# A change to a kernel

A Trainium2 kernel in raw Bass. Each change is traced through the code before it is run; then its result is given, and at the end why.

## The inputs

From the reference program:

~~~python
D_MODEL = 1024
BATCH = 1
SEQ = 256
DEPTH = 2
N_EVEN = (DEPTH + 1) // 2
N_ODD = DEPTH // 2
NORM_EPS = 1e-6
D_FF = 2816
CONV_WIDTH = D_MODEL // 2
CONV_GROUPS = 8
CONV_TAPS = 3
RWKV_WIDTH = D_MODEL - CONV_WIDTH
RWKV_HEAD = 64
RWKV_HEADS = RWKV_WIDTH // RWKV_HEAD
DECAY_RANK = 32
ICLR_RANK = 32
GATE_RANK = 96
RWKV_GN_EPS = 64e-5
RWKV_SHIFT_COLS = 3 * RWKV_WIDTH + DECAY_RANK + ICLR_RANK + GATE_RANK
EVEN_IN = 3 * CONV_WIDTH + RWKV_SHIFT_COLS
_RWKV_SPLITS = (RWKV_WIDTH, 2 * RWKV_WIDTH, 3 * RWKV_WIDTH,
                3 * RWKV_WIDTH + DECAY_RANK, 3 * RWKV_WIDTH + DECAY_RANK + ICLR_RANK)
MLA_HEADS = 8
Q_RANK = 384
KV_RANK = 256
NOPE_DIM = 128
ROPE_DIM = 64
V_DIM = 128
QK_DIM = NOPE_DIM + ROPE_DIM
ODD_IN = Q_RANK + KV_RANK + ROPE_DIM
ROPE_THETA = 10000.0
Q_BLOCK = 128
ATTN_SCALE = QK_DIM ** -0.5
N_MIXERS = 3
REL_BUCKETS = 32
REL_EXACT = REL_BUCKETS // 2
REL_MAX_DIST = 128
ATTN_HEADS = 16
HEAD_DIM = D_MODEL // ATTN_HEADS
CMP_STRIDE = 16
def setup_inputs(seed=0):
    out = dict(first_inputs(seed))
    for name, value in second_inputs(seed + 1).items():
        if name != "x":
            out[name + "_2"] = value
    return out
def setup_inputs(seed=0):
    import zlib
    import numpy as np
    out = dict(_drawn_inputs(seed))
    spreads = {}
    factors = {'rwkv_w_up': 3.251,
     'rwkv_k_k': 5.017,
     'rwkv_k_a': 8.0,
     'rwkv_ln_w': 8.0,
     'rwkv_ln_b': 6.703,
     'mla_q_a_norm': 8.0,
     'mla_kv_a_norm': 8.0,
     'mla_q_norm': 8.0,
     'mla_k_norm': 8.0,
     'nsa_cmp_pos_2': 3.92,
     'hgrn_norm_gain_2': 8.0,
     'hgrn_lb_2': 2.912}
    for name, (base, spread) in spreads.items():
        noise = np.random.default_rng([zlib.crc32(name.encode()), seed]).standard_normal(out[name].shape)
        drawn = base * np.exp(spread * noise) if base else spread * noise
        out[name] = __import__('jax').numpy.asarray(drawn.astype(out[name].dtype))
    for name, factor in factors.items():
        out[name] = (out[name] * factor).astype(out[name].dtype)
    return out
~~~

## The kernel

This version passes the check below. Parts that the changes do not touch are left out, as marked.

~~~python
from contextlib import ExitStack
import math
import numpy as np
import concourse.bass as bass
from concourse import mybir
ALU = mybir.AluOpType
ACT = mybir.ActivationFunctionType
AX = mybir.AxisListType
F32 = mybir.dt.float32
F32R = mybir.dt.float32r
I32 = mybir.dt.int32
U32 = mybir.dt.uint32
P = 128
T = 256
NT = T // P
D = 1024
KC = D // P
FF = 2816
FT = FF // P
HALF = 512
# ... lines 21 to 26 left out
def build_program(nc, a, out, stop=None, start=None):
    ctx = ExitStack()
    with ctx:
# ... lines 30 to 40 left out
        xn = sb("xn", [P, NT, D])
        act_hi = sb("act_hi", [P, KC, T], F32R)
        act_lo = sb("act_lo", [P, KC, T], F32R)
# ... lines 44 to 49 left out
        ident = sb("ident", [P, P])
# ... lines 51 to 56 left out
        neg_half = sb("neg_half", [P, T])
        arena = sb("arena", [P, ARENA])
        block_ones = sb("block_ones", [P, P])
# ... lines 60 to 62 left out
        small = sb("small", [P, 256])
        bank = [ctx.enter_context(nc.psum_tensor(f"bank{i}", [P, HALF], F32)) for i in range(8)]
# ... lines 65 to 76 left out
        pe_done = sem("pe_done")
        act_done = sem("act_done")
        dve_done = sem("dve_done")
        pool_done = sem("pool_done")
# ... lines 81 to 86 left out
        block = ctx.enter_context(nc.Block())
# ... lines 88 to 93 left out
        chain = {"pe": 0, "act": 0, "dve": 0, "pool": 0}
        npt = [0]
        def done(kind, ins):
            chain[kind] += 1
            ins.then_inc(done_of[kind], 1)
            return chain[kind]
        def V(dve, ins):
            dve.wait_ge(dve_done, done("dve", ins))
        def A(act, ins):
            act.wait_ge(act_done, done("act", ins))
        def G(pool, ins):
            pool.wait_ge(pool_done, done("pool", ins))
        def end_phase():
# ... lines 107 to 109 left out
            def _(pe):
                pe.drain().then_inc(phase_done, 1)
                pe.wait_ge(phase_done, n)
            @block.scalar
            def _(act):
                act.drain().then_inc(phase_done, 1)
                act.wait_ge(phase_done, n)
            @block.vector
            def _(dve):
                dve.drain().then_inc(phase_done, 1)
                dve.wait_ge(phase_done, n)
            @block.gpsimd
            def _(pool):
                pool.drain().then_inc(phase_done, 1)
                pool.wait_ge(phase_done, n)
        prime = sb("prime", [P, 1])
        @block.vector
        def _(dve):
            dve.memset(prime[:, :], 0.0).then_inc(a_lo_done, 2)
            dve.memset(neg_half[:, :], -0.5).then_inc(b_lo_done, 2)
        @block.gpsimd
        def _(pool):
            pool.nop().then_inc(a_used, 2)
            pool.nop().then_inc(b_used, 2)
            pool.nop().then_inc(h_done, 2)
            pool.nop().then_inc(pt_read, 2)
# ... lines 136 to 138 left out
        def param(name, src, n, width=P, tile=0):
# ... lines 140 to 174 left out
        def _(dve):
            dve.memset(tab[32:33, :], -1e30).then_inc(bias_in, 1)
        @block.scalar
        def _(act):
            act.dma_start(tab[0:32, :], a["rel_bias_2"]).then_inc(p_loaded, 16)
            act.dma_start(onehot[:, :], a["c_onehot"]).then_inc(p_loaded, 16)
            act.dma_start(seen[:, :], a["c_seen"]).then_inc(p_loaded, 16)
# ... lines 182 to 185 left out
        def _(pool):
            pool.memset(prow[:, :, :], 0.0).then_inc(prow_zero, 1)
        @block.scalar
        def _(act):
            act.dma_start(ident[:, :], a["c_ident"]).then_inc(p_loaded, 16)
# ... lines 191 to 205 left out
        def _(dve):
            dve.wait_ge(pcol_in, 1)
            dve.tensor_copy(pcol[:, :, :], bank[0][:, 0:3 * P].rearrange("p (a b) -> p a b", a=3)
                            ).then_inc(pcol_done, 1)
        @block.vector
        def _(dve):
            dve.wait_ge(bias_done, 1)
            dve.tensor_scalar(bias_row[:, :], bank[1][0:16, 0:384], 8.0, None, ALU.mult).then_inc(bias_done, 1)
        @block.scalar
        def _(act):
            act.wait_ge(bias_done, 2)
            act.dma_start(bass.AP(scratch, 0, [[P * 512, 16], [513, P], [1, 384]]),
                          bias_row[:, :].unsqueeze(1).to_broadcast((16, P, 384))).then_inc(bias_stored, 16)
        x_loaded = sem("x_loaded")
        @block.sync
        def _(sp):
            sp.dma_start(x[:, :, :], a["x"][0].rearrange("(t p) d -> p t d", p=P)).then_inc(x_loaded, 16)
        @block.scalar
        def _(act):
            act.wait_ge(pcol_done, 1)
            act.wait_ge(x_loaded, 16)
        @block.gpsimd
        def _(pool):
            pool.wait_ge(x_loaded, 16)
# ... lines 230 to 236 left out
        def hi_pair(act, i, s, AW, A0):
# ... lines 238 to 240 left out
            act.activation(hi_a[:, slot, :, :], raw_a[:, slot, :, :], ACT.Copy).then_inc(a_hi_done, 1)
        def lo_pair(dve, i, s, A0):
            slot = (A0 + s) % 2
            dve.wait_ge(a_hi_done, i * 2 + (A0 + s + 1))
            dve.tensor_tensor(lo_a[:, slot, :, :], raw_a[:, slot, :, :], hi_a[:, slot, :, :].bitcast(F32),
                              ALU.subtract).then_inc(a_lo_done, 1)
# ... lines 247 to 254 left out
        def _(act):
            hi_pair(act, 0, 0, (0, 0), 0)
        @block.vector
        def _(dve):
            lo_pair(dve, 0, 0, 0)
# ... lines 260 to 341 left out
            def _(act):
                for s in range(npairs):
                    hi_pair(act, 0, s + 1, AW, A0)
            @block.vector
            def _(dve):
                for s in range(npairs):
                    lo_pair(dve, 0, s + 1, A0)
# ... lines 349 to 367 left out
        def split_act(src, k0, n, ready_dve):
            box = []
            @block.scalar
            def _(act):
                act.wait_ge(dve_done, ready_dve)
                box.append(done("act", act.activation(act_hi[:, k0:k0 + n, :], src, ACT.Copy)))
            @block.vector
            def _(dve):
                dve.wait_ge(act_done, box[0])
                dve.tensor_tensor(act_lo[:, k0:k0 + n, :], src, act_hi[:, k0:k0 + n, :].bitcast(F32), ALU.subtract)
        def out_proj(w, scale):
            update_x(a_used, proj_rows(w, KC, D), scale)
        def update_x(used, ready, scale):
            @block.vector
            def _(dve):
                dve.wait_ge(used, ready)
                if x_free[0]:
                    dve.wait_ge(pool_done, x_free[0])
# ... lines 386 to 399 left out
        def pe_transposes(src, nk, waits=()):
# ... lines 401 to 403 left out
            def _(pe):
                for t, ws in enumerate(waits):
# ... lines 406 to 415 left out
        def transpose_split(src, gain, nk=KC, dst0=0, waits=(), barrier=True):
            base = pe_transposes(src, nk, waits)
            @block.scalar
            def _(act):
                for k in range(nk):
                    act.wait_ge(xpose_done, base + min(nk, 2 * (k // 2) + 2))
                    act.activation(act_hi[:, dst0 + k, :], view(k), ACT.Copy,
                                   scale=gain(k) if gain else 1.0).then_inc(xhi_done, 1)
# ... lines 424 to 432 left out
        def rms_norm_to_act(layer, which, barrier=False):
            sq, ms, rs, xs = [0, 0], [0, 0], [0, 0], [0, 0]
# ... lines 435 to 442 left out
            def _(dve):
                for t in range(NT):
                    dve.wait_ge(act_done, sq[t])
                    ms[t] = done("dve", dve.tensor_scalar(ssq[:, t:t + 1], ssq[:, t:t + 1], 1.0 / D, RMS_EPS,
                                                          ALU.mult, ALU.add))
            inverse_root(ms, rs)
            @block.vector
            def _(dve):
                dve.wait_ge(pool_done, rs[0])
                xs[0] = done("dve", dve.tensor_scalar(xn[:, 0, :], x[:, 0, :], rstd[:, 0:1], None, ALU.mult))
            @block.scalar
            def _(act):
                act.wait_ge(pool_done, rs[1])
                xs[1] = done("act", act.activation(xn[:, 1, :], x[:, 1, :], ACT.Copy, scale=rstd[:, 1:2]))
# ... lines 457 to 466 left out
        def layer_norm(layer, which, last=False):
            counts["ln"] += 1
            n = counts["ln"]
            ms, rs, xs = [0, 0], [0, 0], [0, 0]
            free = x_free[0]
            @block.gpsimd
            def _(pool):
                if n > 1:
                    pool.wait_ge(pool_done, free)
# ... lines 476 to 491 left out
            def _(dve):
                for t in range(NT):
                    dve.wait_ge(pool_done, rs[t])
# ... lines 495 to 505 left out
            if last:
                @block.vector
                def _(dve):
                    dve.wait_ge(pool_done, x_free[0])
                    dve.tensor_tensor(x[:, :, :], x[:, :, :], ln_b[:, :].unsqueeze(1).to_broadcast((P, NT, D)), ALU.add)
# ... lines 511 to 523 left out
            def _(dve):
                for k in range(0, KC, 2):
# ... lines 526 to 529 left out
                    dve.tensor_tensor(act_lo[:, two, :], ln_t[:, two, :], act_hi[:, two, :].bitcast(F32),
                                      ALU.subtract).then_inc(xlo_done, 2)
        ln_t = arena[:, 0:KC * T].rearrange("p (k t) -> p k t", k=KC)
        def ffn(w_gate, w_up, w_down, scale, last_ffn=False):
# ... lines 534 to 555 left out
            def act_tile(act, i, s):
# ... lines 557 to 559 left out
                act.activation(hi_b[:, slot, :], raw_b[:, slot, :], ACT.Copy).then_inc(b_hi_done, 1)
# ... lines 561 to 574 left out
            def dve_tile(dve, i, s):
                slot = (B0 + s) % 2
                dve.wait_ge(b_hi_done, i * 2 + (B0 + s + 1))
                dve.tensor_tensor(lo_b[:, slot, :], raw_b[:, slot, :], hi_b[:, slot, :].bitcast(F32),
                                  ALU.subtract).then_inc(b_lo_done, 1)
# ... lines 580 to 650 left out
        def flat(ap):
            return ap.rearrange("p a b -> p (a b)")
        def conv_rwkv():
# ... lines 654 to 658 left out
            ar = piece(live, 4, 2, 2 * P)
            bt = piece(live + 2048, 4, T)
            kt = piece(live + 3072, 4, T)
            gate = piece(live + 4096, 4, T)
            vtok = piece(live + 5120, 2, HALF)
            bonus = piece(live + 6144, 4, T)
# ... lines 665 to 667 left out
            kk = bktok.rearrange("p a b -> p (a b)").rearrange("p (a t) -> p a t", a=4)
# ... lines 669 to 671 left out
            w_small = xn[:, 0, :]
            small_loaded = sem("small_loaded")
            @block.gpsimd
            def _(pool):
                pool.dma_start(w_small[0:32, 0:512], a["rwkv_w_up"][0]).then_inc(small_loaded, 16)
                pool.dma_start(w_small[32:64, 0:512], a["rwkv_a_up"][0]).then_inc(small_loaded, 16)
                pool.dma_start(w_small[0:96, 512:1024], a["rwkv_g_up"][0]).then_inc(small_loaded, 16)
# ... lines 679 to 683 left out
            def mix(dve, lo, hi):
                V(dve, dve.tensor_tensor(mx[:, lo:hi, :], pT[:, 12 + lo:12 + hi, 1:PITCH - 1],
                                         pT[:, 12 + lo:12 + hi, 2:PITCH], ALU.subtract))
                for i in range(lo, hi):
                    mu = pc("mu", i) if i < 12 else pc(("mu_wa", "mu_g")[i - 12])
# ... lines 689 to 697 left out
            def _(act):
                act.wait_ge(dve_done, m["mix", 12])
                act.activation(dwa[0:32, :], dwa[0:32, :], ACT.Tanh)
                m["tanh"] = done("act", act.activation(dg[0:96, :], dg[0:96, :], ACT.Tanh, scale=0.5))
# ... lines 702 to 724 left out
            def _(pe):
                pe.wait_ge(small_loaded, 48)
                pe.wait_ge(dve_done, m["dg"])
                for i in range(4):
                    o = slice((i % 2) * T, (i % 2) * T + T)
                    c = slice(i * P, i * P + P)
                    pe.matmul(bank[i // 2][:, o], w_small[0:32, c], dwa[0:32, :], start=True, stop=True)
                    pe.matmul(bank[2 + i // 2][:, o], w_small[32:64, c], dwa[32:64, :], start=True, stop=True)
                    ins = pe.matmul(bank[6 + i // 2][:, o], w_small[0:96, 512 + i * P:512 + i * P + P], dg[0:96, :],
# ... lines 734 to 736 left out
                for c in range(2):
                    for i in range(4):
                        ins = pe.transpose(bank[4 + c][:, i * P:i * P + P], mx[:, 8 + i, c * P:c * P + P], ident[:, :])
                m["vtok"] = done("pe", ins)
            @block.scalar
            def _(act):
                act.wait_ge(dve_done, m["mix", 8])
                act.wait_ge(pe_done, m["lora"])
                for j, dst in ((0, ld), (1, aa)):
                    for i in range(4):
                        ins = act.activation(dst[:, i, :], bank[2 * j + i // 2][:, (i % 2) * T:(i % 2) * T + T], ACT.Tanh,
                                             bias=small[:, 4 * j + i:4 * j + i + 1], scale=0.5)
                    m["tanh", j] = done("act", ins)
                act.activation(gate[:, 0:2, :], bank[6][:, :].rearrange("p (a t) -> p a t", a=2), ACT.Copy)
                act.activation(gate[:, 2:4, :], bank[7][:, :].rearrange("p (a t) -> p a t", a=2), ACT.Copy)
                act.wait_ge(pe_done, m["vtok"])
                act.activation(vtok[:, 0, :], bank[4][:, :], ACT.Copy)
                m["gate"] = done("act", act.activation(vtok[:, 1, :], bank[5][:, :], ACT.Copy))
                act.wait_ge(pool_done, m["conv"])
                m["conv_hi"] = done("act", act.activation(act_hi[:, 0:4, :], pT[:, 4:8, 0:T], ACT.Copy))
            E05 = math.exp(-0.5)
            r, k, v = mx[:, 0:4, :], mx[:, 4:8, :], mx[:, 8:12, :]
# ... lines 759 to 764 stand in the diff
            cend = chunks(L)[:, :, P - 1]
            lab = t6
            @block.vector
            def _(dve):
                for i in range(4):
                    V(dve, dve.tensor_scalar(kk[:, i, :], k[:, i, :], pc("rwkv_k_k", i), None, ALU.mult))
                m["kk2"] = done("dve", dve.tensor_tensor(t5, kk[:, :, :], kk[:, :, :], ALU.mult))
                dve.wait_ge(act_done, m["tanh", 0])
                V(dve, dve.tensor_scalar(ld[:, :, :], ld[:, :, :], 1.0, -0.5 * E05, ALU.add, ALU.mult))
                dve.wait_ge(pool_done, m["keep"])
                V(dve, dve.tensor_tensor_scan(flat(L), keep, flat(ld), 0.0, ALU.mult, ALU.add))
                V(dve, dve.tensor_copy(small[:, 8:16], cmid))
                V(dve, dve.tensor_tensor(small[:, 16:24], cend, small[:, 8:16], ALU.subtract))
                V(dve, dve.tensor_tensor(chunks(L), chunks(L), small[:, 8:16].unsqueeze(2).to_broadcast((P, 8, P)), ALU.subtract))
                s2 = small[:, 16:24].rearrange("p (a c) -> p a c", c=2)[:, :, 0]
# ... lines 780 to 785 stand in the diff
                for i in range(4):
                    V(dve, dve.tensor_scalar(kh[:, i, :], kh[:, i, :], pc("rwkv_k_a", i), 1.0, ALU.mult, ALU.add))
                V(dve, dve.tensor_tensor(kh[:, :, :], kh[:, :, :], k, ALU.mult))
# ... lines 789 to 805 stand in the diff
            def _(act):
                act.wait_ge(dve_done, m["logs"])
                act.activation(small[:, 28:32], small[:, 24:28], ACT.Exp)
                for c in range(2):
                    tok = slice(c * P, c * P + P)
                    act.activation(ar[:, :, c, 0:P], lab[:, :, tok], ACT.Exp)
                    act.activation(ar[:, :, c, P:2 * P], L[:, :, tok], ACT.Exp)
# ... lines 813 to 831 stand in the diff
                dve.wait_ge(act_done, m["conv_hi"])
                dve.tensor_tensor(act_lo[:, 0:4, :], pT[:, 4:8, 0:T], act_hi[:, 0:4, :].bitcast(F32), ALU.subtract)
            @block.vector
            def _(dve):
                dve.wait_ge(act_done, m["exps"])
                V(dve, dve.tensor_tensor(kt[:, :, :], bt[:, :, :], kh[:, :, :], ALU.mult))
                V(dve, dve.tensor_tensor(bt[:, :, :], bt[:, :, :], kk[:, :, :], ALU.mult))
                V(dve, dve.tensor_tensor(bt[:, :, :], bt[:, :, :], aa[:, :, :], ALU.mult))
                for c in range(2):
                    tok = slice(c * P, c * P + P)
                    V(dve, dve.scalar_tensor_tensor(ar[:, :, c, 0:P], ar[:, :, c, 0:P], -1.0, kk[:, :, tok], ALU.mult, ALU.mult))
                    V(dve, dve.tensor_tensor(ar[:, :, c, P:2 * P], ar[:, :, c, P:2 * P], r[:, :, tok], ALU.mult))
            end_phase()
            XT = piece(0, 4, 4, P)
            abT = piece(2048, 4, 4, P)
            X = piece(4096, 4, 4, P)
            ct = piece(6144, 4, 4, P)
            ysb = piece(8192, 4, 4, P)
            mm = piece(2048, 2, 8, 3, P)
            zs = xn[:, 0, 0:HALF]
            us = xn[:, 0, HALF:D]
            s0 = sg[:, :, :].rearrange("p a b -> p (a b)")[:, 0:256].rearrange("p (i d) -> p i d", i=4)
            yT = t5
            heads = [(slice(64 * e, 64 * e + 64), i, slice((2 * i + e) * 64, (2 * i + e) * 64 + 64))
                     for e in range(2) for i in range(4)]
            tiles = [slice(c * P, c * P + P) for c in range(2)]
            def four(b, n=4):
                return bank[b][:, 0:n * P].rearrange("p (a b) -> p a b", a=n)
# ... lines 860 to 863 left out
            def _(pool):
                m["zero"] = done("pool", pool.memset(abT[:, :, :, :], 0.0))
                for g in range(4):
                    m["eye", g] = done("pool", pool.tensor_copy(X[:, g, :, :], eye4))
            @block.scalar
            def _(act):
                for g in range(4):
                    m["eyeT", g] = done("act", act.activation(XT[:, g, :, :], eye4, ACT.Copy))
            @block.tensor
            def _(pe):
                for g in range(4):
                    c = g // 2
                    for e in range(4 * (g % 2), 4 * (g % 2) + 4):
                        q, i, hv = heads[e]
# ... lines 878 to 882 left out
            def _(dve):
                dve.wait_ge(pool_done, m["zero"])
                for g in range(4):
                    dve.wait_ge(pe_done, m["ab", g])
                    m["abT", g] = done("dve", dve.copy_predicated(abT[:, g, :, :], over_heads(upper[:, 0, :]), four(2 * g)))
                    dve.wait_ge(pool_done, m["eye", g])
# ... lines 889 to 891 left out
            for l in range(1, 7):
                @block.gpsimd
                def _(pool):
                    for g in range(4):
                        if l == 1:
                            pool.wait_ge(dve_done, m["abT", g])
                        else:
                            pool.wait_ge(pe_done, m["y", g])
# ... lines 900 to 903 left out
                def _(pe):
                    for g in range(4):
                        pe.wait_ge(pool_done, m["c", g])
# ... lines 907 to 911 left out
                def _(act):
                    for g in range(4):
                        act.wait_ge(pe_done, m["y", g])
                        m["ys", g] = done("act", act.activation(ysb[:, g, :, :], four(2 * g), ACT.Copy))
# ... lines 916 to 924 left out
                @block.vector
                def _(dve):
                    for g in range(4):
                        dve.wait_ge(pe_done, m["dx", g])
                        if l < 6:
                            done("dve", dve.tensor_tensor(X[:, g, :, :], four(2 * g), X[:, g, :, :], ALU.add))
                        m["x", g] = done("dve", dve.tensor_tensor(XT[:, g, :, :], four(2 * g + 1), XT[:, g, :, :], ALU.add))
            @block.gpsimd
            def _(pool):
                for c in range(2):
                    pool.wait_ge(pe_done, m["y", 3])
                    m["zero", c] = done("pool", pool.memset(mm[:, c, :, :, :], 0.0))
            @block.gpsimd
            def _(pool):
                for i in range(4):
                    G(pool, pool.tensor_scalar(bonus[:, i, :], bonus[:, i, :], pc("rwkv_ln_b", i), None, ALU.add))
# ... lines 941 to 946 stand in the diff
                    for e, (q, i, hv) in enumerate(heads):
                        if c == 0 and e == 0:
                            pe.wait_ge(dve_done, m["x", 3])
                        if c or e >= 4:
                            pe.wait_ge(dve_done, m["mm", (8 * c + e - 4) // 8, (e + 4) % 8])
                        pe.matmul(bank[e % 4][:, 0:2 * P], kt[q, i, tiles[c]], ar[q, i, c, :], start=True, stop=True)
                        m["p", c, e] = done("pe", pe.matmul(bank[e % 4][:, 2 * P:3 * P], bt[q, i, tiles[c]], ar[q, i, c, P:2 * P],
                                                            start=True, stop=True))
                        m["mm", c, e] = chain["dve"] + e + 1
                @block.vector
                def _(dve):
                    dve.wait_ge(pool_done, m["zero", c])
                    for e in range(8):
                        dve.wait_ge(pe_done, m["p", c, e])
                        dve.copy_predicated(mm[:, c, e, 0:2, :], upper[:, :, :].bitcast(U32),
                                            bank[e % 4][:, 0:2 * P].rearrange("p (a b) -> p a b", a=2))
                        n = done("dve", dve.copy_predicated(mm[:, c, e, 2, :], upper[:, 1, :].bitcast(U32), bank[e % 4][:, 2 * P:3 * P]))
                        assert n == m["mm", c, e]
            def solve(c, zb):
                @block.tensor
                def _(pe):
                    pe.wait_ge(dve_done, m["mm", c, 7])
                    if c == 1:
                        pe.wait_ge(dve_done, m["s0"])
                    for e, (q, i, hv) in enumerate(heads):
                        o = bank[zb[e // 4]][:, i * 64:i * 64 + 64]
                        ins = pe.matmul(o, mm[:, c, e, 0, :], vtok[:, c, hv], start=True, stop=(c == 0))
                        if c == 1:
                            ins = pe.matmul(o, ar[q, i, c, 0:P], s0[q, i, :], start=False, stop=True)
                    m["z"] = done("pe", ins)
                @block.scalar
                def _(act):
                    act.wait_ge(pe_done, m["z"])
                    act.activation(zs[:, 0:256], bank[zb[0]][:, 0:256], ACT.Copy)
                    m["zs"] = done("act", act.activation(zs[:, 256:512], bank[zb[1]][:, 0:256], ACT.Copy))
            def apply(c, ub, yb, sb_):
# ... lines 983 to 986 left out
                        ins = pe.matmul(bank[ub][:, e * 64:e * 64 + 64], XT[:, 2 * c + e // 4, e % 4, :], zs[:, e * 64:e * 64 + 64],
                                        start=True, stop=True)
                    m["u"] = done("pe", ins)
                @block.scalar
                def _(act):
                    act.wait_ge(pe_done, m["u"])
                    m["us"] = done("act", act.activation(us, bank[ub][:, :], ACT.Copy))
                @block.tensor
                def _(pe):
                    pe.wait_ge(act_done, m["us"])
                    if c == 0:
                        pe.wait_ge(act_done, m["bktok"])
                        for e, (q, i, hv) in enumerate(heads):
                            o = bank[sb_[e // 4]][q, i * 64:i * 64 + 64]
                            pe.matmul(o, bktok[:, 0, hv], us[:, e * 64:e * 64 + 64], start=True, stop=False)
# ... lines 1002 to 1012 stand in the diff
                    if c == 0:
                        dve.wait_ge(pe_done, m["s"])
                        for i in range(4):
                            for e in range(2):
# ... lines 1017 to 1026 stand in the diff
                for j, src in ((0, bt), (1, kt)):
                    for i in range(4):
                        ins = pe.transpose(bank[6 + j][:, i * P:i * P + P], src[:, i, 0:P], ident[:, :])
                m["bkt"] = done("pe", ins)
            @block.scalar
            def _(act):
                act.wait_ge(pe_done, m["bkt"])
                act.activation(bktok[:, 0, :], bank[6][:, :], ACT.Copy)
                m["bktok"] = done("act", act.activation(bktok[:, 1, :], bank[7][:, :], ACT.Copy))
# ... lines 1036 to 1088 stand in the diff
            H, NOPE, ROPE, QR, KVR = 8, 128, 64, 384, 256
            QK = NOPE + ROPE
            m = {}
            qn = piece(0, NT, H, NOPE)
            qr = piece(2048, NT, H, ROPE)
            kn = piece(3072, NT, H, NOPE)
            kr = piece(5120, NT, H, ROPE)
            vv = piece(6144, NT, H, NOPE)
            cp = piece(8192, NT, 704)
            qnT = piece(9600, H, T)
            knT = piece(11648, H, T)
            qrT = piece(13696, H // 2, T)
            krT = piece(14720, H // 2, T)
            pr = piece(15744, 2, 3 * P)
            prT = piece(16512, 2, 3 * P)
            mask = piece(17280, 3 * P)
# ... lines 1105 to 1111 left out
            exp_scale = small[:, 64:80].rearrange("p (g t h) -> p g t h", g=2, t=NT)
            neg_scale = small[:, 80:96].rearrange("p (g t h) -> p g t h", g=2, t=NT)
# ... lines 1114 to 1130 left out
            def _(pool):
                for i, n in enumerate(("mla_q_norm", "mla_k_norm")):
                    pool.dma_start(rope_g[:, i, :], a[n][0:1, NOPE:QK].to_broadcast((P, ROPE))).then_inc(misc_loaded, 16)
                pool.dma_start(freq, a["c_inv_freq"].to_broadcast((P, 32))).then_inc(misc_loaded, 16)
# ... lines 1135 to 1163 left out
                    m["rs", t] = done("pool", pool.tensor_tensor(out=small[:, 4 + 2 * t:6 + 2 * t], in0=small[:, 2 * t:2 * t + 2],
                                                                 in1=neg_half[:, 0:2], op=ALU.pow))
            @block.vector
            def _(dve):
                dve.wait_ge(act_done, m["ss", 1])
                for t in range(NT):
                    dve.wait_ge(pool_done, m["rs", t])
# ... lines 1171 to 1195 left out
            def _(act):
                act.wait_ge(dve_done, m["arg"])
                m["cs"] = done("act", act.activation(cs[:, :, :, :], arg.rearrange("p (a b c) -> p a b c", a=2, b=2), ACT.Sin))
# ... lines 1199 to 1227 left out
            def key_rotary():
                @block.vector
                def _(dve):
                    z = cp[:, :, 640:704]
                    dve.wait_ge(act_done, m["cs"])
                    sq = rot[:, 0, :, 0:2, :].rearrange("p t a c -> p t (a c)")
# ... lines 1234 to 1238 left out
            def norms(g):
                four = slice(4 * g, 4 * g + 4)
# ... lines 1241 to 1256 left out
                def _(pool):
                    flat16 = stats[:, g, :, :, :].rearrange("p a b c -> p (a b c)")
                    pool.wait_ge(dve_done, m["hs", g])
                    m["hr", g] = done("pool", pool.tensor_tensor(out=flat16, in0=flat16, in1=neg_half[:, 0:16], op=ALU.pow))
                @block.vector
                def _(dve):
                    dve.wait_ge(pool_done, m["hr", g])
# ... lines 1264 to 1307 left out
            def _(act):
                act.wait_ge(dve_done, m["hs", 1])
                for n, (src, dst, gain, ready) in enumerate(jobs):
                    act.wait_ge(pe_done, pe0 + n + 1)
# ... lines 1312 to 1315 left out
            def scores(h):
# ... lines 1317 to 1327 left out
                def _(dve):
                    if h == 0:
                        dve.wait_ge(pool_done, m["mask"])
                    dve.wait_ge(pe_done, m["s", h])
                    if h >= 2:
                        dve.wait_ge(pe_done, m["t", h - 2])
# ... lines 1334 to 1358 left out
            def turn(h):
# ... lines 1360 to 1368 left out
                def _(act):
                    act.wait_ge(pe_done, m["t", h])
                    if h >= 2:
                        act.wait_ge(pe_done, m["o", h - 2])
                    m["pt", h] = done("act", act.activation(prT[:, h % 2, :], bank[2 + h % 2][:, 0:3 * P], ACT.Copy))
            def values(h):
# ... lines 1375 to 1383 left out
                def _(act):
                    act.wait_ge(pe_done, m["o", h])
                    m["hi", h] = done("act", act.activation(act_hi[:, h, :], bank[4 + h % 2][:, 0:T], ACT.Copy))
                @block.vector
                def _(dve):
                    dve.wait_ge(act_done, m["hi", h])
                    m["lo", h] = done("dve", dve.tensor_tensor(act_lo[:, h, :], bank[4 + h % 2][:, 0:T],
                                                               act_hi[:, h, :].bitcast(F32), ALU.subtract))
# ... lines 1392 to 1412 left out
        def nsa():
# ... lines 1414 to 1437 left out
            def _(dve):
                dve.wait_ge(pt_read, moved)
                dve.wait_ge(pool_done, x_free[0])
# ... lines 1441 to 1454 left out
            def _(dve):
                dve.wait_ge(act_done, m["g"])
                dve.tensor_scalar(gates[:, :, :], gates[:, :, :], 0.5, 0.5, ALU.mult, ALU.add)
# ... lines 1458 to 1484 left out
            def _(act):
                for b in range(2):
                    act.wait_ge(pe_done, m["hid", b])
                    m["hid_t", b] = done("act", act.activation(hid_t[0:G4 * NCMP, b, :], bank[4 + b][0:G4 * NCMP, 0:P], ACT.Copy))
# ... lines 1489 to 1495 left out
            def _(act):
                for b in range(2):
                    act.wait_ge(pe_done, m["turn", b])
                    m["gelu"] = done("act", act.activation(hid[:, b, :], bank[6 + b][:, 0:G4 * NCMP], ACT.Gelu_apprx_tanh))
# ... lines 1500 to 1509 left out
            def _(act):
                act.wait_ge(pe_done, m["kc"])
                act.activation(ks[:, :, 0:NCMP], bank[3][:, 0:G4 * NCMP].rearrange("p (g n) -> p g n", g=G4), ACT.Copy)
                act.activation(vc[0:NCMP, :], bank[4][0:NCMP, 0:T], ACT.Copy)
# ... lines 1514 to 1529 left out
            def scores(h):
# ... lines 1531 to 1544 left out
                def _(dve):
                    dve.wait_ge(pe_done, m["s", h])
                    if h >= 3:
                        dve.wait_ge(pe_done, m["t", h - 3])
# ... lines 1549 to 1569 left out
            def turn(h):
# ... lines 1571 to 1582 left out
                def _(act):
                    act.wait_ge(pe_done, m["t", h])
                    if h >= 2:
                        act.wait_ge(pe_done, m["o", h - 2])
# ... lines 1587 to 1590 left out
            def values(h):
# ... lines 1592 to 1606 left out
                def _(act):
                    act.wait_ge(pe_done, m["o", h])
                    m["hi", h] = done("act", act.activation(act_hi[q, h // 2, :], bank[6 + h % 2][q, 0:T], ACT.Copy))
                @block.vector
                def _(dve):
                    dve.wait_ge(act_done, m["hi", h])
                    m["lo", h] = done("dve", dve.tensor_tensor(act_lo[q, h // 2, :], bank[6 + h % 2][q, 0:T],
                                                               act_hi[q, h // 2, :].bitcast(F32), ALU.subtract))
# ... lines 1615 to 1624 left out
        def hgrn():
            H = 8
# ... lines 1627 to 1632 left out
            at = piece(10240, H, 3, P)
# ... lines 1634 to 1639 left out
            def _(pool):
                m["zero"] = done("pool", pool.memset(at[:, :, :, :], 0.0))
            @block.vector
            def _(dve):
                t0, r0 = col_of["lb"]
                m["d"] = done("dve", dve.tensor_tensor(small[:, 16:24], pcol[:, t0, r0 + 8:r0 + 16], pcol[:, t0, r0:r0 + 8], ALU.subtract))
            @block.scalar
            def _(act):
                act.wait_ge(dve_done, m["d"])
                act.activation(lbc, small[:, 16:24], ACT.Sigmoid)
                act.activation(lbn, small[:, 16:24], ACT.Sigmoid, scale=-1.0)
# ... lines 1651 to 1674 left out
            for l in range(9):
                seg = 1 << max(l - 1, 0)
                @block.tensor
                def _(pe):
                    for g in range(2):
                        pe.wait_ge(dve_done, m["fk"] if l == 0 else m["up", l - 1, g])
                        if l >= 2:
                            pe.wait_ge(pool_done, m["upk", l - 1, g])
# ... lines 1683 to 1697 left out
                if 1 <= l < 8:
                    @block.gpsimd
                    def _(pool):
                        for g in range(2):
                            pool.wait_ge(pe_done, m["a", l, g])
# ... lines 1703 to 1706 left out
                            if l > 1:
                                pool.wait_ge(pool_done, m["tot", l - 1, g])
# ... lines 1709 to 1713 left out
                def _(dve):
                    if l == 0:
                        dve.wait_ge(dve_done, m["fk"])
                        dve.wait_ge(pool_done, m["zero"])
                    for g in range(2):
                        dve.wait_ge(pe_done, m["a", l, g])
                        if l == 0:
                            m["up", l, g] = done("dve", dve.tensor_tensor(q[:, hs[g], :], q[:, hs[g], :], f[:, hs[g], :], ALU.mult))
                        elif l < 8:
                            qv = blocks(q, g)
                            if l > 1:
                                dve.wait_ge(pool_done, m["tot", l - 1, g])
# ... lines 1726 to 1739 left out
            on, sq, og = piece(0, NT, D), piece(2048, NT, D), f
# ... lines 1741 to 1756 left out
            def _(act):
                for t, hh in by_half:
                    act.wait_ge(pe_done, m["o", t, hh])
                    m["sq", t, hh] = done("act", act.activation(sq[:, t, hh * HALF:hh * HALF + HALF], bank[2 * t + hh][:, :], ACT.Square))
            for t in range(NT):
                @block.vector
                def _(dve):
                    for hh in range(2):
                        c = 8 * t + 4 * hh
                        dve.wait_ge(act_done, m["sq", t, hh])
                        V(dve, dve.tensor_reduce(ms[:, c:c + 4], heads4(sq, t, hh), AX.X, ALU.add))
                    m["ve", t] = done("dve", dve.tensor_scalar(ms[:, 8 * t:8 * t + 8], ms[:, 8 * t:8 * t + 8], 1.0 / P, RMS_EPS,
                                                               ALU.mult, ALU.add))
                @block.gpsimd
                def _(pool):
                    pool.wait_ge(dve_done, m["ve", t])
                    m["rh", t] = done("pool", pool.tensor_tensor(out=rh[:, 8 * t:8 * t + 8], in0=ms[:, 8 * t:8 * t + 8],
                                                                 in1=neg_half[:, 0:8], op=ALU.pow))
            @block.vector
            def _(dve):
                for t, hh in by_half:
                    c = 8 * t + 4 * hh
                    dve.wait_ge(pool_done, m["rh", t])
# ... lines 1780 to 1787 left out
                def _(dve):
                    dve.wait_ge(xpose_done, base + 2 * i + 2)
                    m["og", i] = done("dve", dve.scalar_tensor_tensor(flat(og[:, pair, :]), bank[4 + i][:, :], pc("hg"),
                                                                      flat(gz[:, pair, :]), ALU.mult, ALU.mult))
                @block.scalar
                def _(act):
                    act.wait_ge(dve_done, m["og", i])
                    m["hi", i] = done("act", act.activation(act_hi[:, pair, :], og[:, pair, :], ACT.Copy))
# ... lines 1796 to 1808 left out
        def second_ffn(n, layer, norm, last=False):
# ... lines 1810 to 1848 left out
        def _(sp):
            sp.wait_ge(phase_done, 4 * nphase[0])
            sp.dma_start(out[0].rearrange("(t p) d -> p t d", p=P), x[:, :, :]).then_inc(out_stored, 16)
            sp.wait_ge(out_stored, 16)
            sp.wait_ge(bias_stored, 16)
# ... lines 1854 to 1886 left out
~~~

## The check

Each version is built for the chip and then run in the instruction-level simulator with its race detector on. The run must end, and the outputs must be finite and agree with the reference within bounds. A version can fail by a data race, a semaphore race, a deadlock, NaN or inf, wrong values, a read of memory that it has not written, or a refusal by the build. The simulator fills memory that was never written with NaN and refuses most reads of bytes that still belong to an earlier tile.

## Change 1, to the kernel above

~~~diff
--- before.py
+++ after.py
@@ -759,6 +759,7 @@
             kh = kt
             t5 = xn[:, 1, :].rearrange("p (a t) -> p a t", a=4)
             t6 = xn[:, 0, :].rearrange("p (a t) -> p a t", a=4)
+            spread = flat(t5)
             def chunks(z):
                 return z.rearrange("p a (c t) -> p (a c) t", c=2)
             cmid = chunks(L)[:, :, P // 2 - 1]
@@ -780,6 +781,19 @@
                 s1 = small[:, 8:16].rearrange("p (a c) -> p a c", c=2)[:, :, 1]
                 V(dve, dve.tensor_tensor(small[:, 24:28], s2, s1, ALU.add))
                 m["logs"] = done("dve", dve.tensor_tensor(lab, L[:, :, :], ld[:, :, :], ALU.subtract))
+            @block.tensor
+            def _(pe):
+                pe.wait_ge(dve_done, m["kk2"])
+                pe.wait_ge(act_done, m["gate"])
+                for t in range(NT):
+                    for i in range(4):
+                        ins = pe.matmul(bank[4][:, 8 * t + 2 * i:8 * t + 2 * i + 2], t5[:, i, t * P:t * P + P],
+                                        block_ones[:, 0:P:64], start=True, stop=True)
+                m["kksum"] = done("pe", ins)
+            @block.vector
+            def _(dve):
+                dve.wait_ge(pe_done, m["kksum"])
+                m["kkmax"] = done("dve", dve.tensor_scalar(small[:, 32:48], bank[4][:, 0:16], 1e-24, None, ALU.max))
                 dve.wait_ge(act_done, m["tanh", 1])
                 V(dve, dve.tensor_scalar(aa[:, :, :], aa[:, :, :], 0.5, 0.5, ALU.mult, ALU.add))
                 V(dve, dve.tensor_scalar(kh[:, :, :], aa[:, :, :], -1.0, None, ALU.add))
@@ -789,17 +803,24 @@
                 for i in range(4):
                     V(dve, dve.scalar_tensor_tensor(bonus[:, i, :], kh[:, i, :], pc("rwkv_r_k", i), r[:, i, :], ALU.mult, ALU.mult))
                 m["rkr"] = chain["dve"]
+            @block.gpsimd
+            def _(pool):
+                pool.wait_ge(dve_done, m["kkmax"])
+                G(pool, pool.tensor_tensor(out=small[:, 32:48], in0=small[:, 32:48], in1=neg_half[:, 0:16], op=ALU.pow))
+                m["kknorm"] = done("pool", pool.tensor_copy(
+                    spread.rearrange("p (h c) -> p h c", h=16), small[:, 32:48].unsqueeze(2).to_broadcast((P, 16, 64))))
             @block.tensor
             def _(pe):
-                def head_sums(src, b):
-                    for i in range(2):
-                        ins = pe.matmul(bank[b + i][:, :], block_ones[:, :], flat(src[:, 2 * i:2 * i + 2, :]), start=True, stop=True)
-                    return done("pe", ins)
-                pe.wait_ge(dve_done, m["kk2"])
-                pe.wait_ge(act_done, m["gate"])
-                m["kksum"] = head_sums(t5, 0)
+                pe.wait_ge(pool_done, m["kknorm"])
+                for t in range(NT):
+                    for i in range(4):
+                        c = (4 * t + i) * P
+                        ins = pe.transpose(bank[i // 2][:, (i % 2) * T + t * P:(i % 2) * T + t * P + P], spread[:, c:c + P], ident[:, :])
+                m["kkinv"] = done("pe", ins)
                 pe.wait_ge(dve_done, m["rkr"])
-                m["rkrsum"] = head_sums(bonus, 2)
+                for i in range(2):
+                    ins = pe.matmul(bank[2 + i][:, :], block_ones[:, :], flat(bonus[:, 2 * i:2 * i + 2, :]), start=True, stop=True)
+                m["rkrsum"] = done("pe", ins)
             def from_banks(b):
                 return [(bank[b + i][:, :].rearrange("p (a t) -> p a t", a=2), slice(2 * i, 2 * i + 2)) for i in range(2)]
             @block.scalar
@@ -813,19 +834,9 @@
                 m["exps"] = done("act", act.activation(bt[:, :, :], L[:, :, :], ACT.Exp, scale=-1.0))
             @block.vector
             def _(dve):
-                dve.wait_ge(pe_done, m["kksum"])
+                dve.wait_ge(pe_done, m["kkinv"])
                 for src, at in from_banks(0):
-                    last = done("dve", dve.tensor_scalar(t5[:, at, :], src, 1e-24, None, ALU.max))
-                m["kkmax"] = last
-            @block.scalar
-            def _(act):
-                act.wait_ge(dve_done, m["kkmax"])
-                m["kknorm"] = done("act", act.activation(t5, t5, ACT.Sqrt))
-            @block.vector
-            def _(dve):
-                dve.wait_ge(act_done, m["kknorm"])
-                V(dve, dve.reciprocal(t5, t5))
-                V(dve, dve.tensor_tensor(kk[:, :, :], kk[:, :, :], t5, ALU.mult))
+                    V(dve, dve.tensor_tensor(kk[:, at, :], src, kk[:, at, :], ALU.mult))
                 dve.wait_ge(pe_done, m["rkrsum"])
                 for src, at in from_banks(2):
                     V(dve, dve.tensor_tensor(bonus[:, at, :], src, v[:, at, :], ALU.mult))
@@ -941,6 +952,7 @@
                 G(pool, pool.tensor_tensor(out=bonus[:, :, :], in0=bonus[:, :, :], in1=gate[:, :, :], op=ALU.mult))
                 for i in range(4):
                     G(pool, pool.tensor_scalar(gate[:, i, :], gate[:, i, :], pc("rwkv_ln_w", i), None, ALU.mult))
+                m["gated"] = chain["pool"]
             def products(c):
                 @block.tensor
                 def _(pe):
@@ -1002,11 +1014,11 @@
                             ins = pe.matmul(o, bktok[:, 1, hv], vtok[:, c, hv], start=False, stop=True)
                         m["s"] = done("pe", ins)
                     for e, (q, i, hv) in enumerate(heads):
-                        o = bank[yb[e // 4]][q, i * P:i * P + P]
-                        pe.matmul(o, us[:, e * 64:e * 64 + 64], mm[:, c, e, 2, :], start=True, stop=False)
-                        ins = pe.matmul(o, vtok[:, c, hv], mm[:, c, e, 1, :], start=False, stop=(c == 0))
+                        o = bank[yb[e // 4]][:, i * 64:i * 64 + 64]
+                        pe.matmul(o, mm[:, c, e, 2, :], us[:, e * 64:e * 64 + 64], start=True, stop=False)
+                        ins = pe.matmul(o, mm[:, c, e, 1, :], vtok[:, c, hv], start=False, stop=(c == 0))
                         if c == 1:
-                            ins = pe.matmul(o, s0[q, i, :], ar[q, i, c, P:2 * P], start=False, stop=True)
+                            ins = pe.matmul(o, ar[q, i, c, P:2 * P], s0[q, i, :], start=False, stop=True)
                     m["y"] = done("pe", ins)
                 @block.vector
                 def _(dve):
@@ -1017,10 +1029,62 @@
                                 q = slice(64 * e, 64 * e + 64)
                                 m["s0"] = done("dve", dve.tensor_scalar(s0[q, i, :], bank[sb_[e]][q, i * 64:i * 64 + 64],
                                                                         small[q, 28 + i:29 + i], None, ALU.mult))
+            yc, ysq = piece(8192, 2, 4, 2, 64), piece(9216, 2, 4, 2, 64)
+            def group_norm(c, yb):
+                mu, var, rs = (small[:, 32 + 24 * c + 8 * n:40 + 24 * c + 8 * n] for n in range(3))
+                def by_head(z):
+                    return z.rearrange("p (e i) -> p i e", e=2).unsqueeze(3).to_broadcast((P, 4, 2, 64))
+                @block.vector
+                def _(dve):
                     dve.wait_ge(pe_done, m["y"])
                     for e in range(2):
-                        q = slice(64 * e, 64 * e + 64)
-                        dve.tensor_copy(yT[q, :, tiles[c]], four(yb[e])[q, :, :])
+                        src = bank[yb[e]][:, 0:256].rearrange("p (i d) -> p i d", i=4)
+                        V(dve, dve.tensor_reduce(mu[:, 4 * e:4 * e + 4], src, AX.X, ALU.add))
+                    V(dve, dve.tensor_scalar(mu, mu, 1.0 / 64, None, ALU.mult))
+                    for e in range(2):
+                        src = bank[yb[e]][:, 0:256].rearrange("p (i d) -> p i d", i=4)
+                        m["yc", c] = done("dve", dve.tensor_tensor(yc[:, c, :, e, :], src, mu[:, 4 * e:4 * e + 4].unsqueeze(2)
+                                                                   .to_broadcast((P, 4, 64)), ALU.subtract))
+                @block.scalar
+                def _(act):
+                    act.wait_ge(dve_done, m["yc", c])
+                    m["ysq", c] = done("act", act.activation(ysq[:, c, :, :, :], yc[:, c, :, :, :], ACT.Square))
+                @block.vector
+                def _(dve):
+                    dve.wait_ge(act_done, m["ysq", c])
+                    V(dve, dve.tensor_reduce(var.rearrange("p (e i) -> p i e", e=2), ysq[:, c, :, :, :], AX.X, ALU.add))
+                    m["var", c] = done("dve", dve.tensor_scalar(var, var, 1.0 / 64, 64e-5, ALU.mult, ALU.add))
+                @block.gpsimd
+                def _(pool):
+                    pool.wait_ge(dve_done, m["var", c])
+                    m["rs", c] = done("pool", pool.tensor_tensor(out=rs, in0=var, in1=neg_half[:, 0:8], op=ALU.pow))
+                @block.vector
+                def _(dve):
+                    dve.wait_ge(pool_done, m["rs", c])
+                    m["yn", c] = done("dve", dve.tensor_tensor(yc[:, c, :, :, :], yc[:, c, :, :, :], by_head(rs), ALU.mult))
+            def gated(c, b):
+                @block.tensor
+                def _(pe):
+                    pe.wait_ge(dve_done, m["yn", c])
+                    for i in range(4):
+                        ins = pe.transpose(bank[b][:, i * P:i * P + P], yc[:, c, i, :, :].rearrange("p a b -> p (a b)"), ident[:, :])
+                    m["yt", c] = done("pe", ins)
+                @block.vector
+                def _(dve):
+                    y = yT[:, :, tiles[c]]
+                    dve.wait_ge(pe_done, m["yt", c])
+                    dve.wait_ge(pool_done, m["gated"])
+                    V(dve, dve.tensor_tensor(y, four(b), gate[:, :, tiles[c]], ALU.mult))
+                    m["yg", c] = done("dve", dve.tensor_tensor(y, y, bonus[:, :, tiles[c]], ALU.add))
+                @block.scalar
+                def _(act):
+                    act.wait_ge(dve_done, m["yg", c])
+                    m["yhi", c] = done("act", act.activation(act_hi[:, 4:8, tiles[c]], yT[:, :, tiles[c]], ACT.Copy))
+                @block.vector
+                def _(dve):
+                    dve.wait_ge(act_done, m["yhi", c])
+                    dve.tensor_tensor(act_lo[:, 4:8, tiles[c]], yT[:, :, tiles[c]], act_hi[:, 4:8, tiles[c]].bitcast(F32),
+                                      ALU.subtract)
             products(0)
             @block.tensor
             def _(pe):
@@ -1036,53 +1100,12 @@
             solve(0, (4, 5))
             products(1)
             apply(0, 6, (7, 4), (5, 6))
+            group_norm(0, (7, 4))
             solve(1, (0, 1))
             apply(1, 2, (5, 6), None)
-            end_phase()
-            sq = piece(0, 4, T)
-            rs = piece(1024, 4, T)
-            halves = [slice(2 * i, 2 * i + 2) for i in range(2)]
-            def sums(b, src, i):
-                return lambda pe: pe.matmul(bank[b + i][:, :], block_ones[:, :], flat(src[:, halves[i], :]), start=True, stop=True)
-            @block.tensor
-            def _(pe):
-                for i in range(2):
-                    m["mu", i] = done("pe", sums(0, yT, i)(pe))
-            @block.vector
-            def _(dve):
-                for i, (src, at) in enumerate(from_banks(0)):
-                    dve.wait_ge(pe_done, m["mu", i])
-                    m["yc", i] = done("dve", dve.scalar_tensor_tensor(yT[:, at, :], src, -1.0 / 64, yT[:, at, :], ALU.mult, ALU.add))
-            @block.scalar
-            def _(act):
-                for i in range(2):
-                    act.wait_ge(dve_done, m["yc", i])
-                    m["sq", i] = done("act", act.activation(sq[:, halves[i], :], yT[:, halves[i], :], ACT.Square))
-            @block.tensor
-            def _(pe):
-                for i in range(2):
-                    pe.wait_ge(act_done, m["sq", i])
-                    m["var", i] = done("pe", sums(2, sq, i)(pe))
-            @block.vector
-            def _(dve):
-                for i, (src, at) in enumerate(from_banks(2)):
-                    dve.wait_ge(pe_done, m["var", i])
-                    m["ve", i] = done("dve", dve.tensor_scalar(rs[:, at, :], src, 1.0 / 64, 64e-5, ALU.mult, ALU.add))
-            @block.scalar
-            def _(act):
-                for i in range(2):
-                    act.wait_ge(dve_done, m["ve", i])
-                    m["sd", i] = done("act", act.activation(rs[:, halves[i], :], rs[:, halves[i], :], ACT.Sqrt))
-            @block.vector
-            def _(dve):
-                for i, at in enumerate(halves):
-                    dve.wait_ge(act_done, m["sd", i])
-                    V(dve, dve.reciprocal(rs[:, at, :], rs[:, at, :]))
-                    V(dve, dve.tensor_tensor(yT[:, at, :], yT[:, at, :], rs[:, at, :], ALU.mult))
-                    V(dve, dve.tensor_tensor(yT[:, at, :], yT[:, at, :], gate[:, at, :], ALU.mult))
-                    m["yg", i] = done("dve", dve.tensor_tensor(yT[:, at, :], yT[:, at, :], bonus[:, at, :], ALU.add))
-            for i in range(2):
-                split_act(yT[:, halves[i], :], 4 + 2 * i, 2, m["yg", i])
+            group_norm(1, (5, 6))
+            gated(0, 7)
+            gated(1, 5)
             end_phase()
             out_proj(a["even_w_out"][0], 1.0)
         def mla():
~~~

### Trace

1. The hunks, in order.
- H1: names `spread = flat(t5)`, a [128,1024] view of `xn[:,1,:]`.
- H2: splits a vector block. New PE sums go into `bank[4][:, 0:16]`, and `kkmax` goes into `small[:,32:48]`.
- H3: Pool pow and spread, then eight PE transposes into banks 0 and 1; the `rkr` sums are kept in banks 2 and 3.
- H4: DVE multiplies `kk` straight from banks 0 and 1; the Sqrt and reciprocal go.
- H5: `m["gated"] = chain["pool"]`.
- H6: the y matmuls swap operands, giving [token, channel] in columns `i*64`.
- H7: `group_norm` and `gated` replace the yT copy; they use `yc`, `ysq` and `small[:,32:80]`.
- H8: calls; one `end_phase` and the old normalisation are removed.

2. H2 shapes. `t5[:, i, t*P:t*P+P]` is [128 channels, 128 tokens], and `block_ones[:, 0:P:64]` is [128,2], with columns 0 and 64. The output is [128 tokens, 2] at column 8t+2i: t=0,i=0 gives 0:2; t=0,i=3 gives 6:8; t=1,i=3 gives 14:16. All 16 columns are written. Each matmul is its own group. A later `start=True` clears bits and not data (the Trainium skill, PSUM page), so earlier columns survive.

3. Is bank 4 free then? It held the `vtok` transposes, which ACT reads into `vtok[:,0,:]`. PE does `pe.wait_ge(act_done, m["gate"])`, and `m["gate"]` counts the copy after that one on ACT's queue. ScalarE's queue is strict FIFO, so the read has ended. The same wait covers the tanh reads of banks 0 to 3. The `t5` write is covered by `m["kk2"]`.

4. Can the new DVE wait on `kksum` close a cycle? PE needs `kk2`, which precedes that wait on DVE, and `gate`. In its printed block ACT needs `mix` 8, `lora` and `vtok` for `gate`; the conv wait comes after it. None needs a DVE instruction after `logs`. No cycle.

5. H3 writes `spread`, the bytes of `t5`. The readers of `t5` are the `kksum` matmuls. Pool waits `kkmax`, which followed a wait on `kksum`. Pool's pow runs through `G`, so the copy sees finished `small` values. `neg_half` was written by DVE at the start and `[:,0:16]` has 16 columns. No operand is in PSUM, which Pool cannot access. Pool's earlier conv work lies in left-out lines, but the printed DVE code waits on its result only through `conv_hi`, later on the queue.

6. Indices of spread. Column (8t+2i+e)*64+c equals (4t+i)*128+e*64+c. The transpose takes `c=(4*t+i)*P`, 128 wide. For t=1,i=2 that is columns 768:896, giving partitions e*64+c in `bank[1][:, 128:256]`. `from_banks(0)` views bank 1 as [128,2,256] with slice 2:4, so i=2, tokens 128:256 match. All 1024 columns of the two banks are written. Sources and outputs are fp32, so the narrow-transpose warnings do not apply.

7. H4. `max(s,1e-24)**-0.5` is the former reciprocal of the square root. `kk` is written in place with one PSUM input, and `V` orders each write before the `exps` block reads `kk`. `m["kkmax"]` and `m["kknorm"]` have no remaining old users among the printed lines. The `rkr` sums still wait on `m["rkr"]`, which DVE reaches without waiting on Pool's spread.

8. H6 arithmetic. `mm[:,c,e,2,:]` is [j,t] and `us` is [j,d], so the output is [t,d], the transpose of the former [d,t]. The third term has K=64: `ar[q,i,c,P:2P]` is [64,128] and `s0[q,i,:]` is [64,64], both on partitions `q`. Do the groups disturb each other, now that each covers all four quadrants? For e=0, the start and the accumulates complete their group before e=1 starts at columns 64:128; i=3 takes 192:256. No two are open at once. Different row tiles in one bank: each 64-row matmul shares rows with the 128-row matmuls around it, and the second half's `q` works in the other bank.

9. Banks in apply. For c=0, `yb=(7,4)`. Bank 4 held z, read before `zs`; bank 7 held the k transposes, read before the `bktok` wait. For c=1, `yb=(5,6)` held the state sums. DVE reads those for `s0`, and `solve(1)` waits on `m["s0"]`. DVE's read of 7 and 4 in `group_norm(0)` overlaps PE in 0, 1, 2, 5, 6 only. For c=1 the vector block in apply issues nothing.

10. `group_norm` storage. `yc` takes 8192:9216 and `ysq` 9216:10240, exactly the old `ysb`. `mm` is 2*8*3*128 = 6144 columns from 2048, ending at 8192. Are `ysb` reads over? DVE's `m["x",3]` followed the last `dx`, and the new DVE writes come later still. The `small` columns are 32:56 for c=0 and 56:80 for c=1, clear of 8:32, and the earlier 32:48 use is behind an `end_phase`.

11. Indices of `group_norm`. `mu` is indexed 4e+i. `var` is viewed as p i e from (e i), so `ysq[:,c]`, shaped [4,2,64], reduces to index 4e+i. `by_head(rs)` reads the same index, broadcast to (P,4,2,64): three free dims, within tensor_tensor's 3-D patterns. The two-pass variance divides by 64 and adds 64e-5, as the removed code did.

12. Waits in `group_norm`. Two `yc` instructions increment and the second's count is kept, so ACT's wait covers both. DVE rewrites `yc` only after waiting on `ysq` and then `rs`. Each `V` orders the reductions before their readers. `m["y"]` is overwritten, but `group_norm(0)` is traced before `apply(1)`. `products(1)` precedes the new DVE increments, so its assertion is undisturbed.

13. Deadlock around step 12? ACT's Square for c=0 precedes `solve(1)`'s copies. It needs DVE's `yc`, which needs PE's y(0), already earlier on PE. DVE places `s0` before `group_norm(0)`, so PE's `solve(1)` is not held by it. Pool's pow follows the G chain, whose waits are on earlier work.

14. `gated`. Bank 7 is rewritten after `m["yn",0]` and bank 5 after `m["yn",1]`, both later than DVE's last reads of them. `yc[:,c,i]` flattens to e*64+d, so the transposed partition is the channel within pair i, matching `gate` and `bonus`. `m["gated"]` is the last Pool count after the `ln_w` loop, so it covers `bonus` too. `yT` is fully written before ACT's `yhi`; act_lo waits on it, and `end_phase` drains before `out_proj`. The two tiles cover 0:256, so `act_hi[:,4:8]` is complete.

15. Forecast. No failing access stands in the printed lines. The riskiest new access is Pool overwriting `t5` through `spread` after PE read it; `pool.wait_ge(dve_done, m["kkmax"])` closes it, since `kkmax` itself waits on `kksum`. What remains is the left-out users of `small` and the position of `live`. The version is expected to pass.

Verdict before the run: it passes the check (chance of passing: 86 in 100).

### Result

The version passed the check.

## Why change 1 passed

A near version failed with a data race:

~~~text
RaceCondition: Single-core race (core 0)
WRITE(xn) without proper synchronization with prior op READ(xn) which is Activation instruction #162, but this WRITE is only synchronized with Activation instructions through #159.
Prior Instruction I-1333 : ACT Activation out=[dt.float32@arena_set+10292:[[18484, 128], [512, 4], [1, 128]]] in=[dt.float32@xn_set:[[2048, 128], [256, 4], [1, 128]], 0, 1, 0] func=ActivationFunctionType.Exp 
Current Instruction I-1314 :  PL TensorCopy wait:S[pool_done]>=30 out=[dt.float32@xn_set:[[2048, 128], [1, 1024]]] in=[dt.float32@small_set+32:[[256, 128], [1, 16], [0, 64]]]  update:S[pool_done]++1
~~~

From that version to this one (the hunks that bear on the fault; 2 others are left out):

~~~diff
--- before.py
+++ after.py
@@ -760,5 +760,5 @@
             t5 = xn[:, 1, :].rearrange("p (a t) -> p a t", a=4)
             t6 = xn[:, 0, :].rearrange("p (a t) -> p a t", a=4)
-            spread = w_small
+            spread = flat(t5)
             def chunks(z):
                 return z.rearrange("p a (c t) -> p (a c) t", c=2)
~~~

The riskiest new access is Pool's copy into `spread`. With `spread = flat(t5)` it writes `xn[:,1,:]`. The readers of the old `t5` values are the `kksum` matmuls; DVE's `kkmax` follows `dve.wait_ge(pe_done, m["kksum"])`, and Pool starts with `pool.wait_ge(dve_done, m["kkmax"])`. The old contents are dead by then.

The near version set `spread = w_small`, that is `xn[:, 0, :]`, the bytes of `t6`, which is `lab`. ACT reads them in `act.activation(ar[:, :, c, 0:P], lab[:, :, tok], ACT.Exp)`. The message names this pair: an Exp from `xn_set` at offset 0, shape [256, 4] by [1, 128] (`tok` of c = 0), against Pool's TensorCopy of 1024 columns into `xn_set` at offset 0. Pool was ordered only through Activation #159, while the Exp is #162. Those Exps wait on `m["logs"]`, and nothing in Pool's chain waits for them: `kkmax` carries `kksum`, which carries `gate`, an earlier ACT instruction. That 159 comes from that `gate` chain is likely; the message does not say so.

The rule, from the code and the message: a buffer that another engine reads may be overwritten only behind a wait that covers that engine's last read of it.

On a chip. No chip run of this version is shown, and a pass in the simulator leaves that open.

The trace in hindsight. Step 5 decided it: the readers of `t5` are the `kksum` matmuls, and Pool's wait on `kkmax` follows them. Steps 4 and 5 leaned partly on left-out lines (736 and earlier on PE, the Pool conv work); the pass settles those for the simulator. Step 15's doubt about `live` closes too: the message puts `ar` for c = 0 at arena 10292, above 10240 where `ysq` ends. Its other doubt, unseen users of `small`, raised no report in the run.

To carry over. When a change reuses a scratch view as a new destination, list every alias of those bytes and every engine that still reads them, and check that the writer's wait chain reaches the last reader and not merely some instruction on that engine.
